# A change to a kernel

A Trainium2 kernel in raw Bass. Each change is traced through the code before it is run; then its result is given, and at the end why.

## The inputs

From the reference program:

~~~python
D_MODEL = 1024
BATCH = 1
SEQ = 256
DEPTH = 1
N_META = 16
GDN_HEADS = 8
GDN_DK = 128
GDN_DV = 128
CONV_WIDTH = 4
CHUNK = 64
ATT_HEADS = 8
ATT_KV_HEADS = 2
ATT_HD = 128
ATT_GROUP = ATT_HEADS // ATT_KV_HEADS
IDX_HEADS = 8
IDX_HD = 64
TOPK_MAX = 256
Q_BLOCK = 128
ROPE_THETA = 10000.0
D_FF = 4 * D_MODEL
EPS = 1e-6
GDN_QK_W = GDN_HEADS * GDN_DK
GDN_V_W = GDN_HEADS * GDN_DV
ATT_Q_W = ATT_HEADS * ATT_HD
ATT_KV_W = ATT_KV_HEADS * ATT_HD
SPLITS = (GDN_QK_W, GDN_QK_W, GDN_V_W, GDN_V_W, GDN_HEADS, GDN_HEADS,
          ATT_Q_W, ATT_KV_W, ATT_KV_W, IDX_HEADS * IDX_HD, IDX_HD, IDX_HEADS,
          D_MODEL, D_MODEL)
N_IN = sum(SPLITS)
GRID_W = 64
CTX_LEN = 256
N_HEADS = 8
HEAD_DIM = D_MODEL // 16
QK_W = N_HEADS * 2 * HEAD_DIM
V_W = N_HEADS * 2 * HEAD_DIM
ATTN_SCALE = HEAD_DIM ** -0.5
ROT_FREQS = HEAD_DIM // 4
ROPE_BASE = 10000.0
LAMBDA_STD = 0.1
F_GROUPS = 4
F_GROUP_DIM = D_MODEL // 8
F_W = F_GROUPS * F_GROUP_DIM
Q_OFF = 0
K_OFF = Q_OFF + QK_W
def setup_inputs(seed=0):
    out = dict(first_inputs(seed))
    for name, value in second_inputs(seed + 1).items():
        if name != "x":
            out[name + "_2"] = value
    return out
def setup_inputs(seed=0):
    import zlib
    import numpy as np
    out = dict(_drawn_inputs(seed))
    spreads = {}
    factors = {'gdn_norm': 3.819,
     'post_mix_norm': 3.606,
     'pre_mlp_norm': 4.044,
     'post_mlp_norm': 4.626,
     'ctx_2': 3.254,
     'b_mod_2': 4.923,
     'norm1_g_2': 8.0,
     'norm2_g_2': 8.0,
     'lam_q1_2': 64.0,
     'lam_k1_2': 8.0,
     'lam_q2_2': 8.0,
     'lam_k2_2': 7.838,
     'subln_g_2': 44.262,
     'b_router_group_2': 8.0,
     'b_router_expert_2': 25.706,
     'final_g_2': 23.389}
    for name, (base, spread) in spreads.items():
        noise = np.random.default_rng([zlib.crc32(name.encode()), seed]).standard_normal(out[name].shape)
        drawn = base * np.exp(spread * noise) if base else spread * noise
        out[name] = __import__('jax').numpy.asarray(drawn.astype(out[name].dtype))
    for name, factor in factors.items():
        out[name] = (out[name] * factor).astype(out[name].dtype)
    return out
~~~

## The kernel

This version passes the check below. Parts that the changes do not touch are left out, as marked.

~~~python
import math
from contextlib import ExitStack
import concourse.bass as bass
import numpy as np
from concourse import mybir
D = 1024
KT = D // 128
META = 16
SEQ = 256
T = META + SEQ
H = 8
CH = 128
NCH = SEQ // CH
# ... lines 14 to 22 left out
N_EXP = 16
LAM_INIT = 0.8 - 0.6 * math.exp(-0.0)
EH = D // 2
NGRP = 4
PAIRS = N_EXP // 2
CAP = 64
UNIT_COLS = 256
SLOTS = 6
EXPERT_UNITS = 12
NEG = -3.0e38
TAKEN = -3.3e38
MOD_TILES = 6 * D // 128
MOD_UNITS = MOD_TILES // 2
MOD_SLOTS = 6
QUAD = 32
def _layout(widths):
    at, out = 0, {}
    for name, w in widths:
        out[name] = (at, w)
        at += w
    return out, at
C1, C1_W = _layout([("ident", 128), ("row_sum", 2), ("upper", 128), ("rot_att", 128), ("rot_idx", 128),
                    ("cos_att", T), ("sin_att", T), ("cos_idx", T), ("sin_idx", T),
                    ("meta_upper", 128), ("meta_last", 128), ("levels", LEVELS * 128),
                    ("causal", NCH * T), ("head_rows", H)])
C2, C2_W = _layout([("rot_ax", 128), ("cos_ax", SEQ), ("sin_ax", SEQ), ("dft_d", 256), ("dft_n", 4 * SEQ),
                    ("earlier", 128), ("iota", CAP)])
SM, SM_W = _layout([("g_pre_mix", KT), ("g_post_mix", KT), ("g_pre_mlp", KT), ("g_post_mlp", KT),
                    ("g_n1", KT), ("g_n2", KT), ("g_final", KT), ("conv", 24 * 4), ("gdn_norm", 1),
                    ("subln", 1), ("b_mod", MOD_TILES), ("c", KT * 2), ("dt_bias", H), ("a_log", H),
                    ("b_router", 20)])
C2_AT = C1["upper"][0]
WS, WS_W = _layout([("gba", KT * 16), ("ik", KT * 128), ("iw", KT * 8)])
def weight_order():
    order = [("gk", u) for u in range(4)] + [("gv", u) for u in range(4)] + [("gq", u) for u in range(4)]
    order += [("mod", u) for u in range(6)] + [("av", 0)] + [("mod", u) for u in range(6, 8)]
    order += [("gz", u) for u in range(4)] + [("aq", u) for u in range(4)] + [("ak", 0)]
    order += [("iq", u) for u in range(2)]
    for u in range(4):
        order += [("gate_a", u), ("bg", u)]
    for u in range(4):
        order += [("gate_b", u), ("bd", u)]
    order += [("wo", u) for u in range(4)]
    order += [("mod", u) for u in range(8, 13)]
    order += [("up", u) for u in range(16)]
    order += [("down", u) for u in range(16)]
    order += [("mod", u) for u in range(13, 18)]
# ... lines 70 to 77 stand in the diff
    for pair in range(PAIRS):
        order += [("e_up", 8 * pair + 4 * j + q) for q in range(4) for j in range(2)]
        order += [("e_down", 4 * pair + 2 * j + q) for q in range(2) for j in range(2)]
    return order
def stream_order(used):
    order = list(used)
    for units, before in (((("up", 0), ("up", 1)), ("mod", 11)), ((("q2", 0), ("q2", 1)), ("mod", 16))):
        for unit in units:
            order.remove(unit)
            order.insert(order.index(before), unit)
    return order
USED = weight_order()
ORDER = stream_order(USED)
SPLIT_KINDS = ("gz", "aq", "ak", "iq", "gate_a", "bg", "gate_b", "bd", "wo", "up", "down", "q2", "k2", "v2", "f2", "gate2a", "ao", "gate2f", "fo", "wo2")
SPLIT_UNITS = [unit for unit in USED if unit[0] in SPLIT_KINDS]
SPLIT = {unit: d for d, unit in enumerate(SPLIT_UNITS)}
FIRST_EXPERT = ORDER.index(("e_up", 0))
BASE = FIRST_EXPERT // SLOTS
MORE = 11
EXPERT_SLOTS = SLOTS + MORE
MAX_EXTRA = PAIRS * (SEQ // CAP - 1)
assert EXPERT_SLOTS >= EXPERT_UNITS
assert len(ORDER) % SLOTS == 0 and FIRST_EXPERT % SLOTS == 0
class Steps:
    def __init__(self, eng, sem):
        self.eng, self.sem, self.n = eng, sem, 0
    def __call__(self, ins):
        self.n += 1
        ins.then_inc(self.sem, 1)
    def settle(self):
        self.eng.wait_ge(self.sem, self.n)
class Banks:
    def __init__(self, full, free):
        self.full, self.free = full, free
        self.turn, self.filled, self.freed = 0, [0] * 8, [0] * 8
        self.at, self.full_when, self.free_when = {}, {}, {}
    def take(self, name, drains, bank=None):
        if bank is None:
            bank = self.turn % 8
            self.turn += 1
        before = self.freed[bank]
        self.freed[bank] += drains
        self.at[name] = bank
        self.free_when[name] = self.freed[bank]
        return bank, before
    def fill(self, name):
        bank = self.at[name]
# ... lines 125 to 127 left out
def build(nc, stream, h_in, ctx_in, c1_in, c2_in, sm_in, ws_in, wr_in, lam_in, out):
# ... lines 129 to 132 left out
    with top:
# ... lines 134 to 137 left out
        def sem(name):
            return top.enter_context(nc.semaphore(name))
# ... lines 140 to 165 left out
        ones, eps = sb(top, "ones", 128, 128)[:, :], sb(top, "eps", 128, 1)[:, :]
# ... lines 167 to 172 left out
        with ExitStack() as mixer:
# ... lines 174 to 201 left out
            with ExitStack() as m:
# ... lines 203 to 216 left out
                bias = sb(m, "bias", 128, NCH, T)
# ... lines 218 to 238 left out
        with ExitStack() as m:
            with ExitStack() as same:
                sq_x1 = sb(same, "sq_x1", 128, KT, SEQ)
            q2 = sb(m, "q2", 128, H, SEQ)
# ... lines 243 to 263 left out
            with ExitStack() as same:
                _lat = sb(same, "before_esc", 128, 2, KT, SEQ)
                esc = sb(same, "esc", 128, 2, 2, 512)
                gate2 = sb(same, "gate2", 128, 4, 512)
# ... lines 268 to 334 left out
        def full(eng, name):
            eng.wait_ge(*banks.full_when[name])
            return psum[banks.at[name]]
        def free(name):
            return banks.free[banks.at[name]]
        def emptied(eng, name, but=0):
            eng.wait_ge(banks.free[banks.at[name]], banks.free_when[name] - but)
# ... lines 342 to 347 left out
        sig_ready = sem("sig_ready")
# ... lines 349 to 442 left out
        def _(pe):
# ... lines 444 to 482 left out
            def split_tiles(kind, u, high_x, low_x, n, names, k_ready=lambda k: None, halfway=lambda: None, drains=1):
                s, cnt, d, (high_w, low_w) = split_unit(kind, u)
                dst = [take(name, drains) for name in names]
                into = [dst[j % len(names)][:, 0:n] if len(names) == 2 else dst[0][:, j * n:(j + 1) * n] for j in range(2)]
                for k in range(KT):
                    k_ready(k)
                    for j in range(2):
                        w = high_w[:, k, j * 128:(j + 1) * 128]
                        first = k == 0 and (j == 0 or len(names) == 2)
                        nc.tensor.matmul(into[j], w, high_x(k), start=first, stop=False, skip_group_check=True)
                        nc.tensor.matmul(into[j], w, low_x(k), start=False, stop=False, skip_group_check=True)
                halfway()
                low_parts(d)
                for j in range(2):
                    for k in range(KT):
                        last = nc.tensor.matmul(into[j], low_w[:, k, j * 128:(j + 1) * 128], high_x(k), start=False, stop=(k == KT - 1), skip_group_check=True)
                    if j == 0 and len(names) == 2:
                        done(names[0], last)
                last.then_inc(unit_used[s], 1)
                banks.full_when[names[-1]] = (unit_used[s], cnt)
            def mod_unit(u):
                s, cnt = unit("mod", u)
# ... lines 505 to 510 left out
            def mod_columns(a, b):
                emptied(pe, ("mod_row", b - 1))
                dst = take(("mod", a))
# ... lines 514 to 516 left out
                done(("mod", a), last)
# ... lines 518 to 682 left out
            for u in range(4):
                split_tiles("gz", u, tokens(nT_high), tokens(nT_low), SEQ, [("gz", u)])
# ... lines 685 to 696 left out
            for u in range(4):
                split_tiles("aq", u, tokens(nT_high), tokens(nT_low), SEQ, [("aq", u)])
                if u:
                    rope(u)
            split_tiles("ak", 0, whole(nT_high), whole(nT_low), T, [("ak", 0), ("ak", 1)])
            rope(4)
            split_tiles("iq", 0, tokens(nT_high), tokens(nT_low), SEQ, [("iq", 0)])
            rope(5)
            rope(6)
            split_tiles("iq", 1, tokens(nT_high), tokens(nT_low), SEQ, [("iq", 1)])
            rope(7)
            def first_gate(u):
                split_tiles("gate_a", u, tokens(nT_high), tokens(nT_low), SEQ, [("gate_a", u)])
# ... lines 710 to 717 left out
            for u in range(4):
                if u:
                    first_gate(u)
                split_tiles("bg", u, whole(y_gdn_high), whole(y_gdn_low), SEQ, [("bg", u)],
# ... lines 722 to 734 left out
            def att_values(n):
                qt, h = ATT[n]
                emptied(pe, ("pt", n))
                dst = take(("ao", n), 1)
                g = h // 4
                done(("ao", n), group(dst[:, 0:128], [(av[0:m, i, g * 128:(g + 1) * 128], probT[0:m, n % 2, i * 128:(i + 1) * 128])
                                                      for i, (a, m) in enumerate(key_tiles(qt))]))
            def second_gate(u):
                split_tiles("gate_b", u, tokens(nT_high), tokens(nT_low), SEQ, [("gate_b", u)])
# ... lines 744 to 753 left out
            for u in range(4):
                if u:
                    second_gate(u)
                split_tiles("bd", u, whole(y_dsa_high), whole(y_dsa_low), SEQ, [("bd", u)],
                            lambda k: pe.wait_ge(y_dsa_ready, k + 1) if u == 0 else None)
            for u in range(4):
                split_tiles("wo", u, whole(merged_high), whole(merged_low), SEQ, [("wo", u)],
# ... lines 761 to 768 left out
            for u in range(16):
                split_tiles("up", u, lambda k: nMs[:, k, 0, :], lambda k: nMs[:, k, 1, :], SEQ, [("up", u)],
# ... lines 771 to 805 left out
            def lat(part):
                return lambda k: hcl[:, part, k, :]
            def both(part):
                return lambda k: hcl[:, part:4:2, k, :]
            for u in range(4):
                split_tiles("q2", u, lat(0), lat(1), SEQ, [("q2", u)], lambda k: pe.wait_ge(hcl_ready, k + 1) if u == 0 else None)
                if u == 0:
                    mod_columns(13, 18)
            def rope2(i):
                emptied(pe, ("q2", i) if i < 4 else ("k2", 2 * (i - 4) + 1))
                src = q2[:, 2 * i:2 * i + 2, :] if i < 4 else k2[:, 2 * (i - 4):2 * (i - 4) + 2, 0:SEQ]
# ... lines 817 to 820 left out
            for u in range(4):
                split_tiles("k2", u, both(0), both(1), 512, [("k2", 2 * u), ("k2", 2 * u + 1)])
# ... lines 823 to 830 left out
                    for tp in range(2):
                        for j in range(2):
                            for part in range(2):
                                rows_by_weights(tp, j, k, part, high_w, first=(k == 0 and j == 0 and part == 0))
                low_parts(d)
                for tp in range(2):
                    for j in range(2):
                        for k in range(KT):
                            last = rows_by_weights(tp, j, k, 0, low_w, last=(k == KT - 1))
                    if tp == 0:
                        done(("v2", u, 0), last)
                last.then_inc(unit_used[s], 1)
                banks.full_when[("v2", u, 1)] = (unit_used[s], cnt)
                rope2(4 + u)
            for u in range(2):
                split_tiles("f2", u, lat(0), lat(1), SEQ, [("f2", u)])
            def scores2(n):
                qt, h = ATT[n]
                for i in range(2):
                    dst = take(("s2", n, i), 2)
                    done(("s2", n, i), nc.tensor.matmul(dst[:, :], q2[64 * i:64 * i + 64, h, qt * 128:(qt + 1) * 128],
                                                        k2[64 * i:64 * i + 64, h, :], start=True, stop=True))
            def transpose2(n):
                pe.wait_ge(prob_ready, len(ATT) + n + 1)
                dst = take(("at2", n))
                for i in range(4):
                    last = nc.tensor.transpose(dst[:, i * 128:(i + 1) * 128], esc[:, n % 2, 0, i * 128:(i + 1) * 128], ident)
                done(("at2", n), last)
            def values2(n):
                qt, h = ATT[n]
                emptied(pe, ("at2", n))
                dst = take(("o2", n))
                done(("o2", n), group(dst[:, 0:128], [(v2[:, i, h * 128:(h + 1) * 128], aT[:, n % 2, i * 128:(i + 1) * 128]) for i in range(4)]))
            dft_d, dft_n = cst2("dft_d"), cst2("dft_n")
            def dft_features(g):
                emptied(pe, ("f2", g // 2))
                dst = take(("z", g))
                for nt in range(2):
                    last = nc.tensor.matmul(dst[:, nt * 256:(nt + 1) * 256], f2[:, g, nt * 128:(nt + 1) * 128], dft_d, start=True, stop=True)
                done(("z", g), last)
            def dft_tokens(g):
                emptied(pe, ("z", g))
                dst = take(("four", g), 2)
                done(("four", g), group(dst[:, 0:SEQ], [(zdft[:, g, nt, p * 128:(p + 1) * 128], dft_n[:, (2 * nt + p) * SEQ:(2 * nt + p + 1) * SEQ])
                                                        for nt in range(2) for p in range(2)]))
            pe.wait_ge(roped2_ready, 8)
            scores2(0)
# ... lines 878 to 883 stand in the diff
                    dft_tokens(n - 4)
                if 1 <= n <= len(ATT):
# ... lines 886 to 891 stand in the diff
                done(("hss", j), nc.tensor.matmul(dst[:, :], ones, sq_heads[:, 2 * j:2 * j + 2, :], start=True, stop=True))
# ... lines 893 to 899 stand in the diff
                    split_tiles("ao", u, lambda k: heads_high[:, k, :], lambda k: heads_low[:, k, :], SEQ, [("ao2", u)],
                                lambda k: pe.wait_ge(heads_ready, k // 2 + 1) if u == 0 else None)
                    if u == 0:
                        mod_columns(18, 20)
                for u in pair:
                    split_tiles("gate2f", u, lat(0), lat(1), SEQ, [("gate2f", u)])
                s, cnt, d, (high_w, low_w) = split_unit("fo", half, 512)
                if half == 0:
                    emptied(pe, ("four", 3))
                dst = [take(("fo", u)) for u in pair]
                def four_by_weights(u, j, k, x, w, first=False, last=False):
                    a = u * 256 + j * 128
                    return nc.tensor.matmul(dst[u][:, j * SEQ:(j + 1) * SEQ], w[:, k, a:a + 128], x[:, k, :], start=first, stop=last, skip_group_check=True)
                for u in range(2):
                    for j in range(2):
                        for k in range(4):
                            four_by_weights(u, j, k, four_high, high_w, first=(j == 0 and k == 0))
                            four_by_weights(u, j, k, four_low, high_w)
                low_parts(d)
                for u in range(2):
                    for j in range(2):
                        for k in range(4):
                            last = four_by_weights(u, j, k, four_high, low_w, last=(k == 3))
                    if u == 0:
                        done(("fo", pair[0]), last)
                last.then_inc(unit_used[s], 1)
                banks.full_when[("fo", pair[1])] = (unit_used[s], cnt)
            for u in range(4):
                split_tiles("wo2", u, lambda k: merged2_high[:, k, :], lambda k: merged2_low[:, k, :], SEQ, [("wo2", u)],
                            lambda k: pe.wait_ge(merged2_ready, k // 2 + 1) if u == 0 else None,
                            lambda: add_blocks("ss_x1", sq_x1, SEQ, range(6), lambda k: (h_sq, 2 * KT + k + 1)) if u == 3 else None, drains=0)
            add_blocks("ss_x1", sq_x1, SEQ, range(6, KT), lambda k: (h_sq, 2 * KT + k + 1))
            pe.wait_ge(h_ready, 3 * KT)
            for u in range(20, 24):
                mod_unit(u)
            pe.wait_ge(wr_loaded, 16)
            dst = take("router")
            for k in range(KT):
                pe.wait_ge(h2_ready, k + 1)
                for qt in range(2):
                    last = nc.tensor.matmul(dst[:, qt * 20:(qt + 1) * 20], h2[:, k, qt * 128:(qt + 1) * 128], wr[:, k, :],
                                            start=(k == 0 and qt == 0), stop=(k == KT - 1), skip_group_check=True)
            done("router", last)
            for qt in range(2):
                for i in range(2):
                    dst = take(("ht", qt, i))
# ... lines 946 to 1074 left out
        def _(act):
            step = Steps(act, act_step)
            A = nc.scalar.activation
            def evac(name, dst, width, scale=1.0):
                src = full(act, name)[0:dst.shape[0], 0:width]
                if len(dst.shape) == 3:
                    src = src.rearrange("p (a b) -> p a b", b=dst.shape[2])
                A(dst, src, ACT.Copy, scale=scale).then_inc(free(name), 1)
            def evac_mod(u):
                evac(("mod_row", u), mod_rows[:, u % MOD_SLOTS, :], UNIT_COLS)
            def mod_columns(a, b):
                evac(("mod", a), modT[:, 2 * a:2 * b, :], 4 * (b - a))
# ... lines 1087 to 1095 left out
            def after_unit(kind, u):
                highs(prepared_after(SPLIT[(kind, u)]))
            def rms_root(name, n, dst, width=D):
                A(dst, full(act, name)[:, 0:n], ACT.Sqrt, bias=eps, scale=1.0 / width).then_inc(free(name), 1)
            act.wait_ge(ones_ready, 1)
            A(warm[:, :], eps, ACT.Sqrt)
# ... lines 1102 to 1104 left out
            rms_root("ss_in", T, root[:, :])
            act.wait_ge(sm_loaded, 16)
            A(a1[:, :, :], small("c").rearrange("p (k n) -> p k n", n=2), ACT.Sigmoid).then_inc(sig_ready, 1)
# ... lines 1108 to 1115 left out
            def l2_root(i):
# ... lines 1117 to 1119 left out
                A(prod[:, i % 2, 0:n], full(act, ("l2", i))[:, 0:n], ACT.Sqrt, bias=eps).then_inc(free(("l2", i)), 1)
            for t in range(24):
# ... lines 1122 to 1125 left out
                A(scr[:, t % 2, 0:T], conv_dst(t), ACT.Sigmoid).then_inc(sig_ready, 1)
# ... lines 1127 to 1134 left out
            A(tok[:, 0, :].rearrange("p (g n) -> p g n", n=8), bank[:, 0:48].rearrange("p (g n) -> p g n", n=16)[:, :, 0:8],
              ACT.Sigmoid).then_inc(free("gba"), 1)
# ... lines 1137 to 1139 left out
            step(A(tok[:, 2, :], tok[:, 2, :], ACT.Exp, scale=-1.0))
            step(A(tok[:, 7, 0:8], small("a_log"), ACT.Exp))
            step.settle()
            A(tok[:, 2, :], tok[:, 2, :], ACT.Ln, bias=1.0).then_inc(softplus_ready, 1)
            for u in range(6):
                evac_mod(u)
            evac("ik", ik[:, :], T)
            evac("iw", iw[:, :, :], 16, float(H * 64) ** -0.5)
            for g, m in enumerate((128, 128, META)):
                evac(("av", g), av[0:m, g, :], 256)
            A(tok[:, 5, 0:16], full(act, "gct")[:, 0:16], ACT.Exp).then_inc(free("gct"), 1)
            act.wait_ge(meta_arg_ready, 1)
            A(metas[:, 4, :], metas[:, 4, :], ACT.Exp).then_inc(meta_exp_ready, 1)
            mod_columns(0, 6)
            for h in range(H + 1):
                if h < H:
                    act.wait_ge(decay_arg_ready, h + 1)
                    A(scr[:, h % 2, 256:512], full(act, ("GB", h))[:, 0:256], ACT.Exp).then_inc(free(("GB", h)), 1)
                    A(scr[:, h % 2, 0:256], scr[:, h % 2, 0:256], ACT.Exp).then_inc(decay_exp_ready, 1)
                if h >= 1:
# ... lines 1160 to 1162 left out
                    for ci in range(NCH):
                        sy = g * NCH + ci
                        step(A(k_tail[:, sy, :], bank[:, ci * 128:(ci + 1) * 128], ACT.Copy, scale=scr[:, g % 2, ci * 128 + 127:ci * 128 + 128]))
                        ins = A(v_beta[:, sy, :], bank[:, 256 + ci * 128:384 + ci * 128], ACT.Copy, scale=tok[:, 0, 8 + 8 * ci + g:9 + 8 * ci + g])
# ... lines 1167 to 1170 left out
            for n, (l, g) in enumerate(LEVEL_ITEMS):
# ... lines 1172 to 1176 left out
                evac(("P", n), prod[:, n % 2, 0:w], w)
# ... lines 1178 to 1180 left out
            evac("meta_v", metas[:, 3, :], 128)
            for hg in range(2):
                evac(("S0", hg), state[:, 0, hg * 512:(hg + 1) * 512], 512)
            mod_columns(6, 8)
            for ci in range(NCH):
                for hg in range(2):
                    evac(("vn", ci, hg), scr[:, hg, 512:1024], 512)
# ... lines 1188 to 1190 left out
                for hg in range(2):
                    evac(("o", ci, hg), y_gdn[:, hg * 4:hg * 4 + 4, ci * 128:(ci + 1) * 128], 512)
                if ci == 0:
                    highs(2)
            for u in range(4):
                after_unit("gz", u)
                A(vc[:, 2 * u:2 * u + 2, 0:SEQ], full(act, ("gz", u))[:, :].rearrange("p (a b) -> p a b", b=SEQ), ACT.Sigmoid).then_inc(sig_ready, 1)
                act.wait_ge(sig_ready, 26 + u)
# ... lines 1199 to 1202 left out
            for j in range(4):
                step(A(attn[:, 4 * j:4 * j + 4, :].rearrange("p a b -> p (a b)"), full(act, ("yss", j))[:, :], ACT.Ln, bias=eps, scale=1.0 / 128))
            step.settle()
            for j in range(4):
                A(attn[:, 4 * j:4 * j + 4, :], attn[:, 4 * j:4 * j + 4, :], ACT.Exp, scale=-0.5).then_inc(free(("yss", j)), 1)
            for u in range(4):
                after_unit("aq", u)
                evac(("aq", u), aq[:, 2 * u:2 * u + 2, :], 512)
            after_unit("ak", 0)
            for j in range(2):
                evac(("ak", j), ak[:, j, :], T)
            for u in range(2):
# ... lines 1215 to 1217 left out
                evac(("iq", u), iq[:, 2 * u:2 * u + 2, :], 512)
            def first_gate(u):
                if u >= 2:
                    emptied(act, ("bg", u - 2))
                A(gate[:, u % 2, :], full(act, ("gate_a", u))[:, :], ACT.Sigmoid).then_inc(free(("gate_a", u)), 1)
            def second_gate(u):
# ... lines 1224 to 1227 left out
                A(gate[:, u % 2, :], full(act, ("gate_b", u))[:, :], ACT.Copy if u == 0 else ACT.Sigmoid).then_inc(free(("gate_b", u)), 1)
# ... lines 1229 to 1238 left out
            for n in range(len(ATT) + 4):
                if n < len(ATT):
# ... lines 1241 to 1246 left out
                    A(prob[:, n % 2, 0:nkeys(qt)], lmask[:, n % 2, 0:nkeys(qt)], ACT.Exp, bias=stat[:, n % 2, 0:1],
                      accum_out=stat[:, n % 2, 1:2]).then_inc(pexp_ready, 1)
                if 2 <= n < len(ATT) + 2:
# ... lines 1250 to 1252 left out
                    if k >= 2:
                        act.wait_ge(*banks.full_when[("ao", k - 2)])
# ... lines 1255 to 1257 left out
                if n >= 4:
                    qt, h = ATT[n - 4]
                    evac(("ao", n - 4), y_dsa[:, h, qt * 128:(qt + 1) * 128], 128)
                    if qt == 1:
                        emptied(act, ("ao", n - 4))
                        A(y_dsa_high[:, h, :], y_dsa[:, h, :], ACT.Copy).then_inc(y_dsa_high_ready, 1)
            for u in range(4):
# ... lines 1265 to 1267 left out
                else:
                    emptied(act, ("gate_b", 0))
                    A(gate[:, 0, :], gate[:, 0, :], ACT.Sigmoid).then_inc(sig_ready, 1)
                after_unit("bd", u)
            A(warm[:, :], eps, ACT.Sqrt)
            def square_and_scale(name, i, gains):
                bank = full(act, name)
                A(sq[:, 2 * i:2 * i + 2, :], bank[:, :].rearrange("p (a b) -> p a b", b=SEQ), ACT.Square).then_inc(mix_sq, 1)
                for j in range(2):
                    k = 2 * i + j
                    ins = A(mix[:, k, :], bank[:, j * SEQ:(j + 1) * SEQ], ACT.Copy, scale=gains[:, k:k + 1])
# ... lines 1279 to 1286 left out
            rms_root("ss_mix", SEQ, root[:, 0:SEQ])
# ... lines 1288 to 1290 left out
            rms_root("ss_h1", SEQ, root[:, 0:SEQ])
# ... lines 1292 to 1297 left out
            for u in range(16):
# ... lines 1299 to 1303 left out
                A(up[:, 2 * u:2 * u + 2, 0, :], hidden_now[:, u % 2, :].rearrange("p (a b) -> p a b", b=SEQ), ACT.Square).then_inc(hid_high_ready, 1)
                if u == 0:
                    mod_columns(8, 13)
                    A(lam[:, 6:8], full(act, "lam")[:, 0:2], ACT.Exp).then_inc(free("lam"), 1)
            A(sq[:, :, :], ctxT[:, :, :], ACT.Square).then_inc(sq_ready, 1)
            for u in range(16):
                if u < 15:
                    after_unit("down", u)
                if u == 3:
                    rms_root("ss_ctx", CTX, root[:, 0:CTX])
                if u == 11:
                    act.wait_ge(ctx_plain_ready, 1)
                    A(hcl[:, 2, :, :], hcl_plain[:, 3, :, :], ACT.Copy).then_inc(ctx_high_ready, 1)
                if u % 4 == 3:
                    square_and_scale(("down", u // 4), u // 4, small("g_post_mlp"))
            after_unit("down", 15)
            rms_root("ss_mlp", SEQ, root[:, 0:SEQ])
            for u in range(13, 16):
                evac_mod(u)
            square_blocks(sq1, 1)
            rms_root("ss_x", SEQ, root[:, 0:SEQ])
            for u in range(16, 18):
                evac_mod(u)
            for k in range(KT):
                act.wait_ge(norm_ready, KT + k + 1)
                A(hcl[:, 0, k, :], hcl_plain[:, 1, k, :], ACT.Identity, bias=modT[:, k, 0:1]).then_inc(norm_high_ready, 1)
            for u in range(4):
                after_unit("q2", u)
                evac(("q2", u), q2[:, 2 * u:2 * u + 2, :], 512)
                if u == 0:
                    mod_columns(13, 18)
            for u in range(4):
                after_unit("k2", u)
                evac(("k2", 2 * u), k2[:, 2 * u, :], 512)
                evac(("k2", 2 * u + 1), k2[:, 2 * u + 1, :], 512)
            for u in range(4):
                after_unit("v2", u)
                for tp in range(2):
                    evac(("v2", u, tp), v2[:, 2 * tp:2 * tp + 2, u * 256:(u + 1) * 256], 512)
            for u in range(2):
                after_unit("f2", u)
                evac(("f2", u), f2[:, 2 * u:2 * u + 2, :], 512)
            for n in range(len(ATT) + 4):
                if n < len(ATT):
                    act.wait_ge(nmax_ready, len(ATT) + n + 1)
                    if n >= 2:
                        act.wait_ge(*banks.full_when[("at2", n - 2)])
# ... lines 1351 to 1356 stand in the diff
                    evac(("four", n - 4), four_high[:, n - 4, :], SEQ)
                if 2 <= n < len(ATT) + 2:
                    k = n - 2
                    if k >= 2:
                        act.wait_ge(*banks.full_when[("o2", k - 2)])
                    evac(("at2", k), aT[:, k % 2, :], 512)
                if n >= 4:
                    qt, h = ATT[n - 4]
                    evac(("o2", n - 4), heads[:, h, qt * 128:(qt + 1) * 128], 128)
# ... lines 1366 to 1379 stand in the diff
                        mod_columns(18, 20)
                    after_unit("ao", u)
                for u in pair:
                    after_unit("gate2f", u)
                    if u >= 2:
                        emptied(act, ("fo", u - 2))
                    A(gate2[:, 2 + u % 2, :], full(act, ("gate2f", u))[:, :], ACT.Sigmoid).then_inc(free(("gate2f", u)), 1)
                after_unit("fo", half)
            A(warm[:, :], eps, ACT.Sqrt)
            for u in range(4):
                after_unit("wo2", u)
            square_blocks(sq_x1, 2)
            rms_root("ss_x1", SEQ, root[:, 0:SEQ])
            for u in range(20, 24):
                evac_mod(u)
            act.wait_ge(rexp_arg_ready, 1)
            A(rflat(80, 8), rflat(80, 8), ACT.Exp).then_inc(rexp_ready, 1)
            act.wait_ge(rexp_arg_ready, 2)
            A(rflat(180, 2), rflat(180, 2), ACT.Exp).then_inc(rexp_ready, 1)
            for qt in range(2):
                for i in range(2):
                    evac(("ht", qt, i), h2tok[:, qt, i * 512:(i + 1) * 512], 512)
            mod_columns(20, 24)
            def expert_pass(n, again, count):
                act.wait_ge(*expert_used(n, 3, again))
                A(sg[:, :], psum[0][:, :], ACT.Sigmoid).then_inc(sig_w1_ready, 1)
                act.wait_ge(hid_full, count + 1)
                A(hid[:, :, :], psum[2][:, :].rearrange("p (k c) -> p k c", c=2 * CAP), ACT.Copy).then_inc(hid_ready, 1)
                act.wait_ge(spread_full, count + 1)
                A(spread[:, :], psum[3][:, 0:SEQ], ACT.Copy).then_inc(spread_ready, 1)
                for j in range(2):
                    rows = slice(CAP * j, CAP * (j + 1))
                    A(gate_slot[rows, :], psum[3][rows, SEQ + j:SEQ + j + 1], ACT.Copy).then_inc(gate_slot_ready, 1)
                act.wait_ge(gate_slot_ready, count * 2 + 2)
                for q in range(2):
                    act.wait_ge(*expert_used(n, 8 + 2 * q + 1, again))
                    A(yb_high[:, q * 512:(q + 1) * 512], psum[2 + q][:, :], ACT.Copy, scale=gate_slot[:, 0:1]).then_inc(yb_high_ready, 1)
            for n in range(PAIRS):
                expert_pass(n, 0, n)
            extra = extra_passes(act)
            with act.Fori(0, extra) as x:
                expert_pass(PAIRS, x, x + PAIRS)
            A(warm[:, :], eps, ACT.Sqrt)
            square_blocks(sq2, 3)
            rms_root("ss_out", SEQ, root[:, 0:SEQ])
        @block.vector
        def _(dve):
# ... lines 1427 to 1434 left out
            def inv_rms(name, n):
                emptied(dve, name)
                step(nc.vector.reciprocal(rB[:, 0:n], root[:, 0:n]))
                step.settle()
# ... lines 1439 to 1452 left out
            def after_unit(kind, u):
                lows(prepared_after(SPLIT[(kind, u)]))
            step(nc.vector.memset(ones[:, :], 1.0))
            step(nc.vector.memset(silu_c[:, :, :], 0.0))
            nc.vector.memset(eps, EPS).then_inc(ones_ready, 1)
# ... lines 1458 to 1461 left out
            dve.wait_ge(sig_ready, 1)
            TT(silu_c[:, :, 0:2], small("c").rearrange("p (k n) -> p k n", n=2), a1[:, :, :], mul).then_inc(silu_ready, 1)
            def silu(t):
                dve.wait_ge(sig_ready, t + 2)
                TT(conv_dst(t), conv_dst(t), scr[:, t % 2, 0:T], mul).then_inc(silu_ready, 1)
            def l2_norm(i):
# ... lines 1468 to 1470 left out
                step(nc.vector.reciprocal(r, r))
                step.settle()
# ... lines 1473 to 1477 left out
            for t in range(24):
# ... lines 1479 to 1483 left out
                for back in (1, 2, 3):
                    step.settle()
# ... lines 1486 to 1504 left out
            step.settle()
# ... lines 1506 to 1510 left out
            step.settle()
            step(STT(split(tok[:, 3, :], 8), split(tok[:, 4, :], 8), -1.0, over(tok[:, 7, 0:8], 3), mul, mul))
            step.settle()
# ... lines 1514 to 1529 left out
            step.settle()
# ... lines 1531 to 1533 left out
            step.settle()
# ... lines 1535 to 1537 left out
            step.settle()
# ... lines 1539 to 1552 left out
            def decay_use(h):
# ... lines 1554 to 1557 left out
                step.settle()
# ... lines 1559 to 1614 left out
            def finish_y(j):
# ... lines 1616 to 1619 left out
                step.settle()
                step(TT(yj, yj, vc[:, 2 * j:2 * j + 2, 0:SEQ], mul))
                step.settle()
                step(CP(y_gdn_high[:, 2 * j:2 * j + 2, :], yj))
                step.settle()
                TT(y_gdn_low[:, 2 * j:2 * j + 2, :], yj, y_gdn_high[:, 2 * j:2 * j + 2, :], sub).then_inc(y_ready, 1)
            def turn(i):
# ... lines 1627 to 1636 left out
                step.settle()
# ... lines 1638 to 1665 left out
            def choose(qt, first, last):
# ... lines 1667 to 1669 left out
                for i in range(first, last):
                    step.settle()
                    step(nc.vector.max(best[:, :], work[:, i % 2, 0:n]))
                    step.settle()
# ... lines 1674 to 1677 left out
                step.settle()
                step(STT(lmask[:, 1, 0:n], work[:, (TOPK // 8) % 2, 0:n], (NEG + TAKEN) / 2, lmask[:, 0, 0:n], ALU.is_le, mul))
                step.settle()
                step(TS(bias[:, qt, 0:n], lmask[:, 1, 0:n], 1.0, 1.0e30, sub, mul))
# ... lines 1682 to 1695 left out
            step.settle()
            for n in range(len(ATT) + 1):
                if n < len(ATT):
# ... lines 1699 to 1702 left out
                    STT(lmask[:, n % 2, 0:w], full(dve, ("lg", n))[:, 0:w], 128.0 ** -0.5, bias[:, qt, 0:w], mul, add).then_inc(free(("lg", n)), 1)
# ... lines 1704 to 1707 left out
                if n >= 1:
# ... lines 1709 to 1711 left out
                    step(nc.vector.reciprocal(stat[:, k % 2, 2:3], stat[:, k % 2, 1:2]))
                    step.settle()
# ... lines 1714 to 1717 left out
            for u in range(4):
                after_unit("gate_b", u)
                emptied(dve, ("gate_b", u))
                if u == 0:
                    dve.wait_ge(sig_ready, 30)
# ... lines 1723 to 1727 left out
                step.settle()
                step(CP(merged_high[:, 2 * u:2 * u + 2, :], block))
                step.settle()
# ... lines 1731 to 1759 left out
            def mod_bias(a, b):
                emptied(dve, ("mod", {16: 6, 40: 18, 48: 20}[b]))
                step(TT(modT[:, a:b, :], modT[:, a:b, :], each(small("b_mod")[:, a:b], 2), add))
            for u in range(16):
# ... lines 1764 to 1767 left out
                step.settle()
                TT(up[:, 2 * u:2 * u + 2, 1, :], split(v, SEQ), up[:, 2 * u:2 * u + 2, 0, :], sub).then_inc(up_ready, 1)
            for u in range(16):
                if u < 15:
                    after_unit("down", u)
                if u == 2:
                    mod_bias(0, 16)
                    step.settle()
# ... lines 1776 to 1790 left out
                    TT(hcl[:, 3, :, :], hcl_plain[:, 3, :, :], hcl[:, 2, :, :], sub).then_inc(ctx_low_ready, 1)
            emptied(dve, "lam")
            step(TT(lam[:, 4:5], lam[:, 7:8], lam[:, 6:7], sub))
            step(TS(small("subln"), small("subln"), 1.0 - LAM_INIT, None, mul))
            step.settle()
            step(TS(lam[:, 5:6], lam[:, 4:5], -LAM_INIT, None, add))
            inv_rms("ss_mlp", SEQ)
            add_to_stream()
            inv_rms("ss_x", SEQ)
            for k in range(KT + 1):
                if k < KT:
                    STT(hcl_plain[:, 1, k, :], hT[:, k, :], a1[:, k, 0:1], rB[:, 0:SEQ], mul, mul).then_inc(norm_ready, 1)
                if k:
                    dve.wait_ge(norm_high_ready, KT + k)
                    STT(hcl[:, 1, k - 1, :], hcl_plain[:, 1, k - 1, :], modT[:, k - 1, 0:1], hcl[:, 0, k - 1, :], add, sub).then_inc(hcl_ready, 1)
            after_unit("down", 15)
            for u in range(4):
                after_unit("q2", u)
            dve.wait_ge(c2_loaded, 16)
            for i in range(8):
                bank = full(dve, ("rot2", i))
                raw = q2[:, 2 * i:2 * i + 2, :] if i < 4 else k2[:, 2 * (i - 4):2 * (i - 4) + 2, 0:SEQ]
                if i:
                    dve.wait_ge(roped2_ready, i)
                TT(split(rot3[:, 0, :], SEQ), split(bank[:, :], SEQ), over(cst2("sin_ax"), 2), mul).then_inc(free(("rot2", i)), 1)
                step(TT(split(rot3[:, 1, :], SEQ), raw, over(cst2("cos_ax"), 2), mul))
                step.settle()
                emptied(dve, ("rot2", i))
                TT(raw, split(rot3[:, 0, :], SEQ), split(rot3[:, 1, :], SEQ), add).then_inc(roped2_ready, 1)
                after_unit(*(("k2", i) if i < 4 else ("v2", i - 4)))
            for u in range(2):
                after_unit("f2", u)
            for n in range(len(ATT) + 1):
                if n < len(ATT):
                    st = stat2[:, n % 2, :]
                    for i in range(2):
                        nc.vector.tensor_reduce(st[:, i:i + 1], full(dve, ("s2", n, i))[:, :], AX, ALU.max, negate=True).then_inc(free(("s2", n, i)), 1)
                    dve.wait_ge(banks.free[banks.at[("s2", n, 1)]], banks.free_when[("s2", n, 1)] - 1)
                    TS(st[:, 2:4], st[:, 0:2], 0.125, None, mul).then_inc(nmax_ready, 1)
                if n >= 1:
                    k = n - 1
                    st = stat2[:, k % 2, :]
                    emptied(dve, ("s2", k, 0))
                    emptied(dve, ("s2", k, 1))
                    step(nc.vector.reciprocal(st[:, 6:8], st[:, 4:6]))
                    step.settle()
                    step(TT(st[:, 7:8], st[:, 7:8], lam[:, 5:6], mul))
# ... lines 1838 to 1843 stand in the diff
                    TT(four_low[:, g, :], psum[banks.at[("four", g)]][:, 0:SEQ], four_high[:, g, :], sub).then_inc(free(("four", g)), 1)
            for j in range(4):
# ... lines 1846 to 1853 stand in the diff
                step.settle()
                TT(heads_low[:, 2 * j:2 * j + 2, :], heads[:, 2 * j:2 * j + 2, :], heads_high[:, 2 * j:2 * j + 2, :], sub).then_inc(heads_ready, 1)
# ... lines 1856 to 1863 stand in the diff
                for u in pair:
                    after_unit("gate2f", u)
                for u in pair:
                    emptied(dve, ("gate2f", u))
                    m = merged2[:, 2 * u:2 * u + 2, :]
                    TT(rot3[:, u % 2, :], gate2[:, 2 + u % 2, :], full(dve, ("fo", u))[:, :], mul).then_inc(free(("fo", u)), 1)
                    emptied(dve, ("ao2", u))
                    emptied(dve, ("fo", u))
                    step(TT(m, m, split(rot3[:, u % 2, :], SEQ), add))
                    step.settle()
                    step(CP(merged2_high[:, 2 * u:2 * u + 2, :], m))
                    step.settle()
                    TT(merged2_low[:, 2 * u:2 * u + 2, :], m, merged2_high[:, 2 * u:2 * u + 2, :], sub).then_inc(merged2_ready, 1)
                after_unit("fo", half)
            for u in range(4):
                after_unit("wo2", u)
            mod_bias(16, 40)
            step.settle()
            step(STT(a2[:, :], modT[:, 32:40, 0], 1.0, small("g_n2"), add, mul))
            for u in range(4):
                bank = full(dve, ("wo2", u))
                for j in range(2):
                    k = 2 * u + j
                    STT(hT[:, k, :], bank[:, j * SEQ:(j + 1) * SEQ], modT[:, 16 + k, 0:1], hT[:, k, :], mul, add).then_inc(h_ready, 1)
            inv_rms("ss_x1", SEQ)
            def normed_block(k):
                step(STT(h2[:, k, :], hT[:, k, :], a2[:, k:k + 1], rB[:, 0:SEQ], mul, mul))
                return step.n
            normed_at = normed_block(0)
            for k in range(KT):
                following = normed_block(k + 1) if k + 1 < KT else None
                dve.wait_ge(dve_step, normed_at)
                TS(h2[:, k, :], h2[:, k, :], modT[:, 24 + k, 0:1], None, add).then_inc(h2_ready, 1)
                normed_at = following
            nc.vector.memset(yb[:, 0:512], 0.0).then_inc(yb_cleared, 1)
            for j in range(4):
                step(nc.vector.memset(rflat(300 + j, 1), float(4 - j)))
            rank = over(rflat(300, 4), 2)
            def r2(a, n=4):
                return rflat(a, 2 * n).rearrange("p (q n) -> p q n", n=n)
            def one(a):
                return each(rflat(a, 2), 4)
            def now(ins):
                step(ins)
                step.settle()
            def first_of(dst, src, best_at, tmp, tmp2):
                now(nc.vector.tensor_reduce(rflat(best_at, 2), src, AX, ALU.max))
# ... lines 1911 to 1934 left out
            now(nc.vector.reciprocal(rflat(192, 2), rflat(190, 2)))
            now(TS(rflat(194, 2), rflat(180, 2), 1.0, None, add))
            now(nc.vector.reciprocal(rflat(196, 2), rflat(194, 2)))
# ... lines 1938 to 1952 left out
            step.settle()
# ... lines 1954 to 2095 left out
def _stream(x):
# ... lines 2097 to 2099 left out
    offsets2 = {"q2": 0, "k2": 1024, "v2": 2048, "f2": 3072, "gate2a": 3584, "gate2f": 4608}
    whole = {"mod": x["w_mod_2"][0], "bg": x["w_branch_gdn"][0], "bd": x["w_branch_dsa"][0], "wo": x["w_out"][0], "up": x["w_up"][0],
             "ao": x["w_attn_out_2"][0], "wo2": x["w_out_2"][0]}
    s = np.empty((len(ORDER), 128, KT * UNIT_COLS), np.float32)
    for i, (kind, u) in enumerate(ORDER):
# ... lines 2105 to 2107 left out
        elif kind in offsets2:
            s[i] = _unit(w_in2, every, slice(offsets2[kind] + c.start, offsets2[kind] + c.stop))
        elif kind in whole:
            s[i] = _unit(whole[kind], every, c)
        elif kind == "down":
            cp, kg = divmod(u, 4)
            s[i] = _unit(x["w_down"][0], slice(kg * D, (kg + 1) * D), slice(cp * 256, (cp + 1) * 256))
        elif kind == "fo":
            s[i] = _unit(x["w_four_out_2"][0], slice(0, 512), slice(u * 512, (u + 1) * 512))
        elif kind == "e_up":
# ... lines 2118 to 2172 left out
~~~

## The check

Each version is built for the chip and then run in the instruction-level simulator with its race detector on. The run must end, and the outputs must be finite and agree with the reference within bounds. A version can fail by a data race, a semaphore race, a deadlock, NaN or inf, wrong values, a read of memory that it has not written, or a refusal by the build. The simulator fills memory that was never written with NaN and refuses most reads of bytes that still belong to an earlier tile.

## Change 1, to the kernel above

~~~diff
--- before.py
+++ after.py
@@ -70,8 +70,11 @@
     order += [("q2", u) for u in range(4)] + [("k2", u) for u in range(4)] + [("v2", u) for u in range(4)]
     order += [("f2", u) for u in range(2)]
     for half in range(2):
-        for u in (2 * half, 2 * half + 1):
-            order += [("gate2a", u)] + ([("mod", 18), ("mod", 19)] if u == 0 else []) + [("ao", u)]
+        if half == 0:
+            order += [("gate2a", 0), ("gate2a", 1), ("mod", 18), ("mod", 19), ("ao", 0), ("ao", 1)]
+        else:
+            for u in (2, 3):
+                order += [("gate2a", u), ("ao", u)]
         order += [("gate2f", 2 * half), ("gate2f", 2 * half + 1), ("fo", half)]
     order += [("wo2", u) for u in range(4)]
     order += [("mod", u) for u in range(20, 24)]
@@ -878,6 +881,8 @@
             for n in range(len(ATT) + 3):
                 if n + 1 < len(ATT):
                     scores2(n + 1)
+                if n == 0:
+                    split_tiles("gate2a", 0, lat(0), lat(1), SEQ, [("gate2a", 0)])
                 if 2 <= n < 6:
                     dft_features(n - 2)
                 if 4 <= n < 8:
@@ -886,6 +891,7 @@
                     transpose2(n - 1)
                 if n >= 3:
                     values2(n - 3)
+            split_tiles("gate2a", 1, lat(0), lat(1), SEQ, [("gate2a", 1)])
             pe.wait_ge(sq_ready, 15)
             for j in range(4):
                 dst = take(("hss", j))
@@ -893,7 +899,8 @@
             for half in range(2):
                 pair = (2 * half, 2 * half + 1)
                 for u in pair:
-                    split_tiles("gate2a", u, lat(0), lat(1), SEQ, [("gate2a", u)])
+                    if u >= 2:
+                        split_tiles("gate2a", u, lat(0), lat(1), SEQ, [("gate2a", u)])
                     if u == 0:
                         mod_unit(18)
                         mod_unit(19)
@@ -1351,6 +1358,9 @@
                     for i in range(2):
                         A(esc[:, n % 2, i, :], full(act, ("s2", n, i))[:, :], ACT.Exp, bias=stat2[:, n % 2, 2 + i:3 + i], scale=0.125,
                           accum_out=stat2[:, n % 2, 4 + i:5 + i]).then_inc(free(("s2", n, i)), 1)
+                if n == 2:
+                    evac(("gate2a", 0), gate2[:, 0, :], 512)
+                    after_unit("gate2a", 0)
                 if 2 <= n < 6:
                     evac(("z", n - 2), zdft[:, n - 2, :, :], 512)
                 if 4 <= n < 8:
@@ -1366,14 +1376,23 @@
             emptied(act, ("o2", len(ATT) - 1))
             A(sq_heads[:, :, :], heads[:, :, :], ACT.Square).then_inc(sq_ready, 1)
             for j in range(4):
-                rms_root(("hss", j), 512, q2[:, 2 * j:2 * j + 2, :].rearrange("p a b -> p (a b)"), 128)
+                step(A(q2[:, 2 * j:2 * j + 2, :].rearrange("p a b -> p (a b)"), full(act, ("hss", j))[:, :], ACT.Ln, bias=eps, scale=1.0 / 128))
+            step.settle()
+            for j in range(4):
+                A(q2[:, 2 * j:2 * j + 2, :], q2[:, 2 * j:2 * j + 2, :], ACT.Exp, scale=-0.5).then_inc(free(("hss", j)), 1)
+            after_unit("gate2a", 1)
             for half in range(2):
                 pair = (2 * half, 2 * half + 1)
                 for u in pair:
-                    after_unit("gate2a", u)
                     if u >= 2:
+                        after_unit("gate2a", u)
                         emptied(act, ("ao2", u - 2))
-                    A(gate2[:, u % 2, :], full(act, ("gate2a", u))[:, :], ACT.Sigmoid).then_inc(free(("gate2a", u)), 1)
+                    if u == 0:
+                        emptied(act, ("gate2a", 0))
+                        A(gate2[:, 0, :], gate2[:, 0, :], ACT.Sigmoid).then_inc(sig_ready, 1)
+                        A(gate2[:, 1, :], full(act, ("gate2a", 1))[:, :], ACT.Sigmoid).then_inc(free(("gate2a", 1)), 1)
+                    elif u >= 2:
+                        A(gate2[:, u % 2, :], full(act, ("gate2a", u))[:, :], ACT.Sigmoid).then_inc(free(("gate2a", u)), 1)
                     if u == 0:
                         evac_mod(18)
                         evac_mod(19)
@@ -1838,6 +1857,8 @@
                     step(TS(esc[:, k % 2, 0, :], esc[:, k % 2, 0, :], st[:, 6:7], None, mul))
                     step.settle()
                     STT(esc[:, k % 2, 0, :], esc[:, k % 2, 1, :], st[:, 7:8], esc[:, k % 2, 0, :], mul, add).then_inc(prob_ready, 1)
+                if n == 2:
+                    after_unit("gate2a", 0)
                 if 5 <= n < 9:
                     g = n - 5
                     emptied(dve, ("four", g), 1)
@@ -1846,8 +1867,6 @@
                 emptied(dve, ("hss", j))
                 r = q2[:, 2 * j:2 * j + 2, :].rearrange("p a b -> p (a b)")
                 hj = heads[:, 2 * j:2 * j + 2, :].rearrange("p a b -> p (a b)")
-                step(nc.vector.reciprocal(r, r))
-                step.settle()
                 step(STT(hj, hj, small("subln"), r, mul, mul))
                 step.settle()
                 step(CP(heads_high[:, 2 * j:2 * j + 2, :], heads[:, 2 * j:2 * j + 2, :]))
@@ -1856,8 +1875,11 @@
             for half in range(2):
                 pair = (2 * half, 2 * half + 1)
                 for u in pair:
-                    after_unit("gate2a", u)
-                    emptied(dve, ("gate2a", u))
+                    if u:
+                        after_unit("gate2a", u)
+                        emptied(dve, ("gate2a", u))
+                    else:
+                        dve.wait_ge(sig_ready, 31)
                     m = merged2[:, 2 * u:2 * u + 2, :].rearrange("p a b -> p (a b)")
                     TT(m, gate2[:, u % 2, :], full(dve, ("ao2", u))[:, :], mul).then_inc(free(("ao2", u)), 1)
                     after_unit("ao", u)
~~~

### Trace

1. The hunks, in order.
 - `weight_order`: half 0 becomes gate2a 0, gate2a 1, mod 18, mod 19, ao 0, ao 1; half 1 keeps its order.
 - PE: `gate2a 0` runs at loop trip n = 0 and `gate2a 1` after the loop. The `for half` loop loses its half-0 gate2a calls. PSUM bank rotation shifts.
 - ACT loop: at n = 2 it copies gate2a 0 raw into `gate2[:, 0, :]` and calls `after_unit`.
 - ACT after the loop: hss becomes Ln, settle, Exp in `q2`; the half-0 sigmoids are rearranged, one incrementing `sig_ready`.
 - DVE: `after_unit("gate2a", 0)` moves to n = 2; the reciprocal on `r` goes; u = 0 waits for `sig_ready` 31.

2. Does PE consume units in stream order? PE issues gate2a 0, gate2a 1, then for u = 0 mod 18, mod 19 and ao 0, then for u = 1 only ao 1, then gate2f 0, gate2f 1, fo 0. That is the new list exactly. The moves in `stream_order` concern up and q2 only, and the length of `ORDER` is unchanged, so its assertion still holds.

3. Stream slots, with gate2a 0 at position p and six slots. ao 0 is now p+4 and reuses the slot of p-2, f2 0; ao 1 is p+5 and reuses f2 1. gate2f 0 at p+6 reuses gate2a 0. Every predecessor is consumed by PE before its successor is needed, so no load waits on a later unit.

4. Split preparation. `prepared_after`, `highs` and `lows` are left out. ACT's printed `highs(2)` ahead of gz fits two units ahead. Number gate2a 0 as d: gate2a 1 is d+1, ao 0 is d+2, ao 1 is d+3. ACT calls in order d, d+1, d+2, d+3.
 DVE calls d (n = 2), d+2, d+1, d+3. Could DVE wait for ao2 0 before the lows of ao 0 exist? With two ahead, `after_unit("gate2a", 0)` covers ao 0, and gate2a 1 was covered after f2 1. After ao 0 DVE covers ao 1 and gate2f 0; those need ACT's highs, given after gate2a 1 and ao 0. The late call for d+1 then asks for fewer units than are already prepared. Whether that is a no-op rests on unseen code; nothing printed makes it a fault.

5. Bank rotation at the start of the loop. Relative to s2(0,0) = b0: s2(0,1) b1, s2(1,·) b2 and b3, gate2a 0 b4, s2(2,·) b5 and b6, at2 0 b7. At n = 2: s2(3,·) b0 and b1, z0 b2, at2 1 b3. At n = 3: s2(4,0) b4.
 gate2a 0's predecessor in b4 is eight takes back: past four s2, f2 1, f2 0 and rot2 7, it is v2(3,1), emptied by an ACT copy already due. s2(4,0) needs the gate2a 0 copy, done by ACT at n = 2. That trip needs nmax for n = 2 (from DVE, out of s2(2,·)), at2 0 and gate2a 0; s2(2,·), at2 0 and gate2a 0 are all issued by PE before n = 3. No cycle appears.
 Later takes keep their mutual distance of eight, so the middle trips are unaltered.

6. Banks after the loop: gate2a 1 at index 0, hss at 1 to 4, mod rows 5 and 6, ao2 0 at 7, mod(18) at 8. Index 8 reuses gate2a 1's bank. Does ACT free it in time? ACT runs the gate2a 1 sigmoid, which carries `then_inc(free(("gate2a", 1)), 1)`, before `evac_mod(18)`. ao2 1 at index 9 reuses hss 0, freed by its Exp. PE's hss waits `sq_ready` 15 and ACT reaches that without needing gate2a 1, so the order is acyclic.

7. Is `gate2[:, 0, :]` free during attention? The dummy `before_esc` takes 2·8·256·4 = 16 KiB, then esc 8 KiB and gate2 8 KiB: 32 KiB, the size of an `hcl` with four parts of 8 KiB. That suggests gate2 overlays part 3, the context low part; the aliasing allocation itself is left out. Part 3 is read by k2 and v2. ACT has already waited on `full` of ("v2", 3, 1), set by the last v2 matmul; the Trainium skill's TensorE page states that matmuls complete in program order. So those reads are over before n = 2. gate2a itself reads `lat(0)` and `lat(1)`, outside esc and gate2.

8. Copy, then sigmoid in place, on ACT. Same-engine order does not make the written data visible, but `emptied(act, ("gate2a", 0))` waits for the copy's own increment on that bank's semaphore. Later tenants only raise it further and start after it. DVE then reads after `sig_ready` 31. The count: one for c, 24 for conv gives 25, four gz gives 29, gate_b 0 gives 30 (DVE printed waiting for 30), so the new increment is 31. No other `sig_ready` increment is printed in between; `sig_w1_ready` is separate.
 For u = 1 DVE still does `emptied(dve, ("gate2a", 1))`. At u = 2 the overwrite of slot 0 follows `emptied(act, ("ao2", 0))`, hence after DVE's read.

9. The norm. Ln takes bias eps and scale 1/128; Exp with scale -0.5 gives the inverse root that Sqrt plus reciprocal gave. `step.settle()` separates Ln and Exp. Each hss bank has one drain, incremented by its Exp; PSUM reads by Ln are complete then. DVE's `emptied(dve, ("hss", j))` orders its read of `r`. Does the removed settle matter elsewhere? The following STT reads `heads` (ACT, ordered before hss), `subln` (settled long before) and `r`; nothing pending on DVE feeds it. `q2` was the output here before too, and ACT's waits on every s2 bank put the score matmuls first.
 ACT supports Ln and Exp, and the same Ln/Exp form already serves yss. Table loads cost time only, since the Trainium skill's ScalarE page says a pass places a load before each activation that needs one.

10. Weighing. The riskiest new access is the early write of `gate2[:, 0, :]`, closed by the `v2` full waits and, towards DVE, by `sig_ready` 31. Bank rotation and stream slots show no cycle. What remains open is DVE's out-of-order `after_unit("gate2a", 1)` against unseen `lows`; a monotone counter makes it empty. The forecast is a pass.

Verdict before the run: it passes the check (chance of passing: 80 in 100).

### Result

The version passed the check. It also gave the right result on a Trainium2 chip.

## Why change 1 passed

A near version deadlocked:

~~~text
DeadlockException: Deadlock detected!
simulate(): machine quiescent with 23 timeline(s) still parked — deadlock:
  Core 0: PE waits for ACT, ACT waits for PE.
  The program has branches, so an instruction said to be still to come may never run.
  Core 0: PE is stuck at I-6466 (Matmult, kernel.py:519): bank_free1 (Sem109) is 59 and must be >= 60. ACT I-10601 (Activation, kernel.py:1089) would add 1, but ACT is stuck at it; 3 more instructions would add to it.
[cut]
~~~

From that version to this one:

~~~diff
--- before.py
+++ after.py
@@ -1391,5 +1391,6 @@
                         emptied(act, ("gate2a", 0))
                         A(gate2[:, 0, :], gate2[:, 0, :], ACT.Sigmoid).then_inc(sig_ready, 1)
-                    else:
+                        A(gate2[:, 1, :], full(act, ("gate2a", 1))[:, :], ACT.Sigmoid).then_inc(free(("gate2a", 1)), 1)
+                    elif u >= 2:
                         A(gate2[:, u % 2, :], full(act, ("gate2a", u))[:, :], ACT.Sigmoid).then_inc(free(("gate2a", u)), 1)
                     if u == 0:
~~~

The risk is a circular wait between PE and ACT over a PSUM bank. PE now issues `split_tiles("gate2a", 1, ...)` before the hss group. Counting takes from gate2a 1 as 0, hss are 1 to 4, the two mod rows 5 and 6, ao2 0 is 7, and the `take(("mod", a))` of `mod_columns(18, 20)` is 8. The rule from the code is `bank = self.turn % 8`, so take 8 gets gate2a 1's bank and must wait until ACT has drained it.

ACT runs in program order. In this version the sigmoid of ("gate2a", 1), with `then_inc(free(("gate2a", 1)), 1)`, stands in the `u == 0` branch, ahead of `evac_mod(18)` and `mod_columns(18, 20)`. The bank is therefore freed before ACT waits for mod 18.

In the near version the `else` left that sigmoid to u = 1, behind ACT's `mod_columns(18, 20)`. The message fits: PE is stuck at a Matmult because `bank_free1` is 59 and must be 60, while ACT is stuck at an activation that would itself add 1 to that semaphore. Likely these are the mod-column matmul and its `evac(("mod", a), ...)`. The sigmoid is likely among the "3 more instructions" behind it.

The trace in hindsight. Step 6 decided it: it found that mod(18), at index 8, reuses gate2a 1's bank, and that the sigmoid frees it before `evac_mod(18)`. The near run bears this out. Step 4 guessed a preparation distance of two from `highs(2)`, with `prepared_after`, `highs` and `lows` left out; step 7 inferred the overlay of gate2 from sizes, its allocation being left out. Step 6 also takes one bank per mod row from left-out code. The pass settles in the simulator that DVE's late `after_unit("gate2a", 1)` neither deadlocks nor fails the check, and the right result on the chip agrees.

To carry over. When a PSUM fill is moved earlier on PE under a rotating bank counter, count eight takes on and check that the drain of the moved fill stands, on ACT's in-order queue, before any ACT wait on the bank's next tenant.
